# A change to a kernel

A Trainium2 kernel in raw Bass. Each change is traced through the code before it is run; then its result is given, and at the end why.

## The inputs

From the reference program:

~~~python
D_MODEL = 1024
BATCH = 1
SEQ = 512
DEPTH = 1
MIX_WIDTH = D_MODEL
HEAD_DIM = 64
ATT_WIDTH = MIX_WIDTH // 2
ATT_HEADS = ATT_WIDTH // HEAD_DIM
IDX_HEADS = 4
IDX_DIM = HEAD_DIM
TOPK_MAX = 256
Q_BLOCK = 128
ROPE_THETA = 10000.0
INDEXER_SCALE = (IDX_HEADS ** -0.5) * (IDX_DIM ** -0.5)
SSD_WIDTH = MIX_WIDTH - ATT_WIDTH
SSD_HEAD_DIM = 64
SSD_HEADS = SSD_WIDTH // SSD_HEAD_DIM
SSD_GROUPS = 2
D_STATE = 64
CONV_WIDTH = 4
CONV_CH = SSD_WIDTH + 2 * SSD_GROUPS * D_STATE
CHUNK = 128
N_GROUPS_MOE = 4
EXPERTS_PER_GROUP = 4
N_EXPERTS = N_GROUPS_MOE * EXPERTS_PER_GROUP
TOP_K_IN_GROUP = 2
EXPERT_FF = 256
ALPHA = (2 * DEPTH) ** 0.25
BETA = (8 * DEPTH) ** -0.25
LN_EPS = 1e-5
IN_SPLIT_SIZES = (ATT_WIDTH, HEAD_DIM, HEAD_DIM, IDX_HEADS * IDX_DIM, IDX_DIM, IDX_HEADS, SSD_WIDTH, CONV_CH, SSD_HEADS)
IN_WIDTH = sum(IN_SPLIT_SIZES)
IN_SPLIT_POINTS = tuple(int(v) for v in np.cumsum(IN_SPLIT_SIZES)[:-1])
BLOCK = 128
EPS = 1e-6
MLA_HEADS = 8
MLA_NOPE = 64
def setup_inputs(seed=0):
    out = dict(first_inputs(seed))
    for name, value in second_inputs(seed + 1).items():
        if name != "x":
            out[name + "_2"] = value
    return out
def setup_inputs(seed=0):
    import zlib
    import numpy as np
    out = dict(_drawn_inputs(seed))
    spreads = {}
    factors = {'conv_b': 2.947,
     'b_route_group': 4.511,
     'b_route_expert': 4.594,
     'norm_attn_2': 4.921,
     'b_gate_2': 14.94,
     'norm_ckv_2': 3.734,
     'q_norm_mla_2': 5.187,
     'k_norm_mla_2': 4.442,
     'q_norm_dil_2': 4.383,
     'k_norm_dil_2': 5.154,
     'b_router_group_2': 19.601,
     'b_router_expert_2': 30.57,
     'norm_ffn_2': 6.447}
    for name, (base, spread) in spreads.items():
        noise = np.random.default_rng([zlib.crc32(name.encode()), seed]).standard_normal(out[name].shape)
        drawn = base * np.exp(spread * noise) if base else spread * noise
        out[name] = jnp.asarray(drawn.astype(out[name].dtype))
    for name, factor in factors.items():
        out[name] = (out[name] * factor).astype(out[name].dtype)
    return out
~~~

## The kernel

This version passes the check below. Parts that the changes do not touch are left out, as marked.

~~~python
from contextlib import ExitStack, nullcontext
import numpy as np
import concourse.bass as bass
from concourse import mybir
F32 = mybir.dt.float32
BF16 = mybir.dt.bfloat16
F32R = mybir.dt.float32r
I32 = mybir.dt.int32
U32 = mybir.dt.uint32
ALU = mybir.AluOpType
ACT = mybir.ActivationFunctionType
AX = mybir.AxisListType.X
P = 128
SEQ = 512
TT = SEQ // P
DM = 1024
KD = DM // P
HD = 64
# ... lines 19 to 24 left out
CONV_W = 4
ALPHA = 2.0 ** 0.25
# ... lines 27 to 32 left out
E1, G1 = 16, 4
E2, G2 = 32, 4
S1, S2 = 96, 64
W_SLOTS = 4
# ... lines 37 to 43 stand in the diff
        ("b_gate", 2 * DM), ("norm_ffn", DM), ("b2", G2 + E2)]
VEC_AT = {}
_at = 0
# ... lines 47 to 67 left out
def constants():
# ... lines 69 to 100 left out
    own = k[:, None] - k[None, :]
# ... lines 102 to 104 left out
class Chain:
    def __init__(self, eng, sem, start=0):
        self.eng, self.sem, self.n = eng, sem, start
# ... lines 108 to 111 left out
class Core:
    def __init__(self, nc, ctx, d):
        self.nc, self.ctx, self.d = nc, ctx, d
        self.uid = 0
        self.held = ExitStack()
        self.held_sems = []
        self.gathered = [0] * (4 + 2 * TT)
        self.w_in = [ctx.enter_context(nc.semaphore(f"weights_in{i}")) for i in range(2)]
        self.chunks_loaded = 0
        self.gather_sems = [ctx.enter_context(nc.semaphore(f"gathered{i}")) for i in range(4 + 2 * TT)]
    def sem(self, name):
        self.uid += 1
        sem = self.held.enter_context(self.nc.semaphore(f"{name}_{self.uid}"))
        self.held_sems.append(sem)
        return sem
    def lasting_sem(self, name):
        return self.ctx.enter_context(self.nc.semaphore(name))
# ... lines 129 to 132 left out
    def sb(self, ctx, name, shape, dt=F32, side="left"):
        return ctx.enter_context(self.nc.sbuf_tensor(name, shape, dt, side=side))
    def ps(self, ctx, name, shape=(P, 512), dt=F32):
        return ctx.enter_context(self.nc.psum_tensor(name, list(shape), dt))
# ... lines 137 to 147 left out
    def load_chunk(self, sp, chunk):
        slot = self.chunks_loaded % 2
# ... lines 150 to 163 left out
def bc(ap, axis, n):
    shape = list(ap.shape)
    shape.insert(axis, n)
    return ap.unsqueeze(axis).broadcast_to(shape)
# ... lines 168 to 199 left out
def transpose_tiles(k, name, src, dst, blocks):
    nc = k.nc
    with ExitStack() as s:
# ... lines 203 to 205 left out
        with nc.Block() as block:
# ... lines 207 to 222 left out
            def _(act):
                for b in range(1, blocks, 2):
                    act.wait_ge(turned, b + 1)
                    w = dst(b).shape[0]
                    act.activation(dst(b), bank[0:w, b % 4, :], ACT.Copy).then_inc(copied[1], 1)
# ... lines 228 to 230 left out
FEW = HD + IDX_HEADS + SSD_HEADS
CONV_BLOCKS = 6
ROPE_BLOCKS = 8
def place_block1(k, ctx):
# ... lines 235 to 239 left out
    k.x1 = k.sb(k.ctx, "x_res", [P, TT, DM])
    k.row_stats = k.sb(k.ctx, "row_stats", [P, TT, 2, 6])
    k.logits = k.sb(k.ctx, "logits", [P, TT, G2 + E2])
    with ExitStack() as over:
        k.w1_over_rows = [k.sb(over, f"e2_w1_{i}", [P, KD * 2 * FF]) for i in (2, 3)]
    k.turned_rows(k.ctx, "xT")
    k.v = k.sb(ctx, "v1", [P, TT, FEW])
    k.ropeT = k.sb(ctx, "ropeT", [P, ROPE_BLOCKS, SEQ])
# ... lines 248 to 254 stand in the diff
def front(k, ctx):
    nc, d = k.nc, k.d
# ... lines 257 to 270 left out
        for tt in tiles:
            ins = dve.max(best[:, tt], scores[tt][:])
        step(ins)
        for tt in tiles:
# ... lines 275 to 278 left out
    with ExitStack() as s:
# ... lines 280 to 292 left out
        consts_in, small_in, vec_in = k.sem("consts_in"), k.sem("small_in"), k.sem("vec_in")
        x_in = [k.sem(f"x_in{i}") for i in range(4)]
# ... lines 295 to 304 left out
        dots, relued, used = k.sem("idx_dots"), k.sem("idx_relued"), k.sem("idx_used")
# ... lines 306 to 310 left out
        with nc.Block() as block:
# ... lines 312 to 336 left out
            def _(pe):
# ... lines 338 to 365 left out
                def sums():
# ... lines 367 to 459 left out
            def _(act):
# ... lines 461 to 491 left out
                for s in range(NB):
# ... lines 493 to 499 left out
                    elif s < CONV0 or s >= LATE0:
# ... lines 501 to 503 left out
                        act.activation(raw[:, r % 2, :], main[s % 4][:], ACT.Copy,
                                       scale=HD ** -0.5 if FIRST[s] < 4 else 1.0).then_inc(raw_ready, 1)
                        act.wait_ge(raw_ready, r + 1)
                        act.sem_inc(main_free, 1)
                    else:
# ... lines 509 to 515 left out
                        act.activation(acc[:, r % 2, :], main[s % 4][:], ACT.Copy,
                                       scale=k.convw[:, r, CONV_W - 1:CONV_W]).then_inc(main_free, 1)
# ... lines 518 to 552 left out
            def _(dve):
# ... lines 554 to 570 left out
                def add_score(u):
# ... lines 572 to 578 left out
                        ins = dve.scalar_tensor_tensor(sc, x, iw[:, tt, h:h + 1], sc, ALU.mult, ALU.add)
                    ins.then_inc(used, 1)
                    dve.wait_ge(used, u + 1)
# ... lines 582 to 588 stand in the diff
                for c in range(1, KD, 2):
                    dve.wait_ge(xh_ready, c + 1)
                    dve.tensor_tensor(k.xl[:, c], xT[:, c], k.xh[:, c].bitcast(F32), ALU.subtract).then_inc(xl_ready[1], 1)
                dve.wait_ge(consts_in, 16)
                dve.wait_ge(vec_in, 32)
# ... lines 594 to 639 left out
def attention(k, name, units, out, lanes=2, stats=None, sync=None, aside=None, retired=None, shared=False, fill=0):
# ... lines 641 to 646 left out
        per = 2 if w == P else 1
        groups.append(dict(first=j, w=w, per=per, seq=[j + lane + lanes * i for lane in range(lanes) for i in range(per)]))
# ... lines 649 to 657 left out
    with ExitStack() as s:
        probs = k.sb(s, f"{name}_probs", [P, NPROB, widest])
        pT = k.sb(s, f"{name}_pT", [P, 2, 512])
        own = stats is None
# ... lines 662 to 835 left out
        ms = k.sb(s2, "ssd_ms", [P, 4, TT])
# ... lines 837 to 957 left out
                    pool.tensor_tensor(At[:, u % 2], bc(k.c("after"), 1, 4), bc(A[:, c, 4 * g:4 * g + 4], 2, P),
                                       ALU.mult).then_inc(at_ready, 1)
# ... lines 960 to 1129 left out
def out_rows(k, name, src, xT, tmp, vecs, loads, router, lg, rows, finished, scale=None, gain_cols=None, early=None, over_rows=None, residual=None):
    nc, x1 = k.nc, k.x1
# ... lines 1132 to 1135 left out
    with ExitStack() as s:
        more = [k.sb(s, f"{name}_more_{x}", [P, 4, 512], F32R) for x in ("hi", "lo")]
# ... lines 1138 to 1145 left out
            k.sem(f"{name}_{n}") for n in ("vec_in", "wr_in", "wr_ready", "hi", "lo", "piece", "done0", "done1", "t_done",
                                           "split_hi", "split_lo", "taken0", "row_ready", "normed", "summed", "ms", "root",
                                           "x_turned", "xT_a", "xT_b", "logits", "step"))
# ... lines 1149 to 1154 left out
        with nc.Block() as block:
# ... lines 1156 to 1291 left out
            def _(dve):
# ... lines 1293 to 1320 left out
                def scaled(tt):
# ... lines 1322 to 1359 left out
def head_rms(k, ctx, name, count, head, then=None):
    H, D = head(0)[0].shape[2:]
    sq = k.sb(ctx, f"{name}_sq", [P, 2, H, D])
    ms, root, total = (k.sb(ctx, f"{name}_{n}", [P, TT, H]) for n in ("ms", "root", "total"))
    def first(dve, step, i):
        x, _, scale = head(i)
# ... lines 1366 to 1372 left out
        x, gain, _ = head(i)
        step(dve.reciprocal(total[:], root[:]))
        for tt in range(TT):
# ... lines 1376 to 1380 left out
def project(k, name, lhsT, chunks, evac, ahead=0, then=(), after=None, turn=None, aside=None, aside_act=None, load=None, ready=0, prefill=False):
# ... lines 1382 to 1390 left out
    with ExitStack() as s:
# ... lines 1392 to 1395 left out
        afters, first, middle, last = after or (0, None, None, None)
        hi_ready, lo_ready, piece_done, done, free, step_d = (
            k.sem(f"{name}_{x}") for x in ("hi", "lo", "piece", "done", "free", "step"))
        with nc.Block() as block:
# ... lines 1400 to 1419 left out
            def _(act):
                for i in range(n):
                    slot, round_ = (q0 + i) % 2, (q0 + i) // 2
# ... lines 1423 to 1491 left out
            def _(dve):
# ... lines 1493 to 1495 left out
                for i in range(n):
# ... lines 1497 to 1503 left out
                    if i < afters:
                        if first:
                            first(dve, step, i).then_inc(first_done, 1)
                        else:
                            dve.sem_inc(first_done, 1)
                        if last:
                            dve.wait_ge(middle_done, i + 1)
                            last(dve, step, i)
                            dve.sem_inc(finished, 1)
def expert_weights(k, name, ctx):
    w1 = [k.sb(ctx, f"{name}_w1_{i}", [P, KD * 2 * FF]) for i in range(W_SLOTS)]
    w2 = [k.sb(ctx, f"{name}_w2_{i}", [P, 2 * DM]) for i in range(W_SLOTS)]
    w1_in, w2_in = ([k.sem(f"{name}_{n}{i}") for i in range(W_SLOTS)] for n in ("w1", "w2"))
    return w1, w2, w1_in, w2_in
def first_loads(sp, weights, slots, w_gu, w_dn):
    w1, w2, w1_in, w2_in = weights
    for e in slots:
        sp.dma_start(w1[e][:], w_gu[e]).then_inc(w1_in[e], 16)
        sp.dma_start(w2[e][:], w_dn[e]).then_inc(w2_in[e], 16)
def route(k, name, E, G, S, lg, ctx, loads, retired, rows, x_in):
# ... lines 1524 to 1536 stand in the diff
        (group_max, group_sum, group_p, first_max, second_max, gap, gap_exp, pair_sum, share, key_max) = (
            k.sb(s, f"{name}_{n}", [P, TT]) for n in ("gmax", "gsum", "gp", "max1", "max2", "gap", "gapexp", "psum",
                                                      "share", "keymax"))
# ... lines 1540 to 1544 left out
        M, ones, before = (k.sb(s, f"{name}_{n}", shape, BF16) for n, shape in (("m", [P, TT, E]), ("ones", [P, P]),
                                                                              ("before", [P, P])))
        full = k.sb(s, f"{name}_full", [P, J])
        above = k.sb(s, f"{name}_above", [P, E, J])
        past = k.sb(s, f"{name}_past", [P, 2, TT, J])
# ... lines 1550 to 1557 stand in the diff
        rbank, totals, tbank, gbank = (k.ps(s, f"{name}_{n}") for n in ("rbank", "totals", "tbank", "gbank"))
        (step_d, diff_ready, exp_ready, m_ready, rank_done, oh_ready, tok_done, bits_ready, xg_ready, tok_ready, hot_ready,
         gates_done) = (
            k.sem(f"{name}_{n}") for n in ("step", "diff", "exp", "mready", "rank", "oh", "tok", "bits", "xg", "tokready",
                                           "hot", "gates"))
        with nc.Block() as block:
# ... lines 1564 to 1568 left out
            def _(pool):
# ... lines 1570 to 1576 left out
                for b in range(2):
                    pool.indirect_dma_start(k.xg[b][:], None, parts, bass.IndirectOffsetOnAxis(
                        ap=k.tok_of[:, b:b + 1], axis=0), bounds_check=GROUPS * SEQ - 1, oob_is_err=False).then_inc(x_in[b], 16)
            @block.tensor
            def _(pe):
# ... lines 1582 to 1590 left out
                for j in range(2 * TT):
                    i, tt = divmod(j, TT)
                    if tt == 0:
                        pe.wait_ge(oh_ready, i + 1)
                    for g in range(GROUPS):
# ... lines 1596 to 1609 stand in the diff
                act.activation(before[:], k.c("before"), ACT.Copy).then_inc(bits_ready, 1)
                act.activation(full[:], k.c("iota")[:, 1:J + 1], ACT.Copy, scale=float(S)).then_inc(bits_ready, 1)
                act.wait_ge(diff_ready, 1)
                act.activation(g_exp[:], g_diff[:], ACT.Exp).then_inc(exp_ready, 1)
                act.wait_ge(diff_ready, 2)
                act.activation(gap_exp[:], gap[:], ACT.Exp).then_inc(exp_ready, 1)
            @block.vector
            def _(dve):
# ... lines 1618 to 1665 left out
                for i in range(2):
                    step(dve.tensor_tensor(hot[:, i], bc(k.c("iota")[:, 0:NT], 1, TT), bc(tile[:, i], 2, NT), ALU.is_equal))
                    step(dve.tensor_tensor(ohj[:, i], hot[:, i], bc(k.c("tok"), 2, NT), ALU.mult))
                    dve.tensor_tensor(ohr[:, i], bc(k.c("iota")[:, 0:S], 1, TT), bc(r[:, i], 2, S),
                                      ALU.is_equal).then_inc(oh_ready, 1)
                dve.wait_ge(tok_done, 1)
                if GROUPS == 1:
                    ins = dve.tensor_scalar(k.tok_of[:], tbank[0:S, 0:NT], float(NO_TOKEN), None, ALU.add)
# ... lines 1674 to 1681 stand in the diff
                step(dve.tensor_copy(k.exp_of[:], tef[:]))
                step(dve.tensor_scalar(k.used[:], cum[0:1, E - 1:E], float(E), None, ALU.add))
                dve.wait_ge(exp_ready, 2)
                step(dve.reduce_sum(group_sum[:], g_exp[:], AX))
# ... lines 1686 to 1711 stand in the diff
        hTh, hTl = ([k.sb(s, f"{name}_hT_{x}{i}", [P, 2 * S], F32R) for i in range(2)] for x in ("hi", "lo"))
        y = [k.sb(s, f"{name}_y{i}", [S, DM]) for i in range(2)]
        xbank = [k.ps(s, f"{name}_xbank{i}") for i in range(2)]
        gbank, ubank = ([k.ps(s, f"{name}_{n}{i}") for i in range(2)] for n in ("gate", "up"))
        ybank = k.ps(s, f"{name}_ybank", (P, 1024))
        turn_banks = xbank, gbank
# ... lines 1718 to 1726 stand in the diff
                tile(0, b, surely)
            with eng.Fori(1, E // R) as i:
                for b in range(R):
                    tile(i, b, surely if b < R - 1 else perhaps)
            def extra(i, b):
                with eng.If(used > R * i + b):
# ... lines 1733 to 1735 left out
        def spare_tiles(eng, extra):
# ... lines 1737 to 1739 left out
            for b in range(NT % R):
                extra(NT // R, b)
        def w2_part(x, b, c, m=None):
            at = 4 * (b % 2) + 2 * c
# ... lines 1744 to 1751 stand in the diff
                used = sp.value_load(k.used[0:1, 0:1], min_val=E, max_val=NT)
                def load(e, i, b):
                    t = R * i + b
                    sp.wait_ge(gu_done, t - (R - 1))
                    sp.dma_start(w1[b][:], w_gu[bass.ds(e, 1)].rearrange("a p n -> (a p) n")).then_inc(w1_in[b], 16)
                    sp.wait_ge(w2_lo, t - (R - 1))
                    sp.dma_start(w2[b][:], w_dn[bass.ds(e, 1)].rearrange("a p n -> (a p) n")).then_inc(w2_in[b], 16)
                def extra(i, b):
                    with sp.If(used > R * i + b):
                        e = sp.value_load(k.exp_of[0:1, bass.ds(R * i + b - E, 1)], min_val=0, max_val=E - 1)
                        load(e, i, b)
# ... lines 1763 to 1768 stand in the diff
                with sp.If(used > E):
                    spare_tiles(sp, extra)
                tail.prefetch(sp)
            @block.gpsimd
            def _(pool):
                used = pool.value_load(k.used[0:1, 0:1], min_val=E, max_val=NT)
                def tile(i, b, more):
                    t = R * i + b
                    if not isinstance(t, int) or t >= 2:
                        pool.wait_ge(x_turned, t - 1)
                        pool.tensor_copy(idx[b % 2][:], k.tok_of[:, bass.ds(t, 1)]).then_inc(idx_ready, 1)
                        pool.wait_ge(idx_ready, t - 1)
# ... lines 1781 to 1791 stand in the diff
                def turn_x(t, b, n):
                    pe.wait_ge(x_in[b % 2], 16 * n + 16)
                    pe.wait_ge(xT_v, t)
                    pe.wait_ge(xT_s, t)
                    pe.sem_inc(x_seen, 1)
# ... lines 1797 to 1807 left out
                def down(t, b):
                    pe.wait_ge(w2_lo, t + 1)
                    pe.wait_ge(hT_ready, t + 1)
                    pe.wait_ge(y_v, t)
                    pe.wait_ge(y_s, t)
# ... lines 1813 to 1817 left out
                    ins.then_inc(y_done, 1)
# ... lines 1819 to 1838 left out
            def _(dve):
# ... lines 1840 to 1842 left out
                def copy_x(t, b):
                    dve.wait_ge(x_turned, t + 1)
                    if not isinstance(t, int) or t >= 2:
                        dve.wait_ge(gu_done, t - 1)
                    dve.tensor_copy(xT[b % 2][:, 0:XH], xbank[0][:, 0:XH]).then_inc(xT_v, 1)
                def take_y(i, b):
# ... lines 1849 to 1855 stand in the diff
                    with more(t + 1):
                        copy_x(t + 1, b + 1)
                    dve.wait_ge(w2_hi, t + 1)
                    dve.tensor_tensor(w2_part(k.xl, b, 0), w2[b][:].rearrange("p (q n) -> p q n", q=4),
                                      w2_part(k.xh, b, 0).bitcast(F32), ALU.subtract).then_inc(w2_lo, 1)
# ... lines 1861 to 1865 left out
                    if not isinstance(t, int) or t >= 2:
                        dve.wait_ge(y_done, t - 1)
# ... lines 1868 to 1877 left out
            def _(act):
                used = act.value_load(k.used[0:1, 0:1], min_val=E, max_val=NT)
                def copy_x(t, b):
                    act.wait_ge(x_turned, t + 1)
                    if not isinstance(t, int) or t >= 2:
                        act.wait_ge(gu_done, t - 1)
                    act.activation(xT[b % 2][:, XH:2 * XH], xbank[1][:, 0:XH], ACT.Copy).then_inc(xT_s, 1)
                def take_y(i, b):
                    t = R * i + b
# ... lines 1887 to 1896 stand in the diff
                    if not isinstance(t, int) or t >= 1:
                        act.wait_ge(hT_ready, t)
                    act.activation(sg[:], gbank[b % 2][:, 0:2 * S], ACT.Silu).then_inc(silu_ready, 1)
                    with more(t + 1):
                        copy_x(t + 1, b + 1)
                    act.wait_ge(w2_in[b], 16 * i + 16)
                    if not isinstance(t, int) or t >= 2:
                        act.wait_ge(y_done, t - 1)
                    act.activation(w2_part(k.xh, b, 0), w2[b][:].rearrange("p (q n) -> p q n", q=4),
                                   ACT.Copy).then_inc(w2_hi, 1)
# ... lines 1907 to 1915 left out
class Slots:
    def __init__(self, E, NT, slots, spares):
        self.of = [t % slots if t < E else (t - E) % spares for t in range(NT)]
        self.turn = [self.of[:t].count(self.of[t]) for t in range(NT)]
        self.last = [max([u for u in range(t) if self.of[u] == self.of[t]], default=None) for t in range(NT)]
def experts_moving(k, name, E, S, x_in, rows, w_gu, w_dn, out, weights, late):
    nc = k.nc
    w1, w2, w1_in, w2_in = weights
    NT, R = most_tiles(E, S), len(w1)
    slot = Slots(E, NT, R, 4)
    GROUPS = P // S
# ... lines 1927 to 1929 left out
    with ExitStack() as s:
# ... lines 1931 to 1934 left out
        hT = k.sb(s, f"{name}_hT", [P, 2 * S])
# ... lines 1936 to 1939 left out
        ybank = [k.ps(s, f"{name}_ybank{i}") for i in range(2)]
        XH = KD * S // 2
        y_out = [k.sem(f"{name}_yout{b}") for b in range(2)]
        (x_turned, xT_v, xT_s, gu_done, silu_ready, prod_ready, h_turned, hT_ready, y_done, y_s) = (
            k.sem(f"{name}_{n}") for n in ("x_turned", "xT_v", "xT_s", "gu", "silu", "prod", "h_turned", "hT", "y_done",
                                           "y_s"))
# ... lines 1946 to 1960 left out
        LATE = 4
# ... lines 1962 to 1965 left out
        sums = out.rearrange("t (m f) -> (t m) f", m=GROUPS)
        with nc.Block() as block:
# ... lines 1968 to 1987 left out
            def _(pool):
                used = pool.value_load(k.used[0:1, 0:1], min_val=E, max_val=NT)
                def put_y(t):
                    pool.wait_ge(y_s, t + 1)
                    if t >= 1:
                        pool.wait_ge(y_out[(t - 1) % 2], 16 * ((t - 1) // 2 + 1))
                    else:
                        pool.wait_ge(k.residual_out, 16 * TT)
                    pool.indirect_dma_start(sums, bass.IndirectOffsetOnAxis(ap=k.tok_of[:, t:t + 1], axis=0), y[t % 2][:],
                                            None, bounds_check=GROUPS * SEQ - 1, oob_is_err=False,
                                            compute_op=ALU.add).then_inc(y_out[t % 2], 16)
# ... lines 1999 to 2097 left out
            def _(act):
                used = act.value_load(k.used[0:1, 0:1], min_val=E, max_val=NT)
                def copy_x(t):
# ... lines 2101 to 2103 left out
                    act.activation(xT[t % 2][:, XH:2 * XH], xbank[1][:, 0:XH], ACT.Copy).then_inc(xT_s, 1)
                def take_y(t):
                    act.wait_ge(y_done, t + 1)
                    if t >= 2:
                        act.wait_ge(y_out[t % 2], 16 * (t // 2))
                    act.activation(y[t % 2][:], ybank[t % 2][0:U, :], ACT.Copy, scale=k.gate_of[:, t:t + 1]).then_inc(y_s, 1)
                def tile(t, more):
# ... lines 2111 to 2119 left out
                    if more is None:
                        take_y(t)
                    elif isinstance(more, Perhaps):
                        with act.If(used < t + 2):
# ... lines 2124 to 2158 stand in the diff
    def turn(self, pe, banks, idle):
        for tt in range(TT):
            if tt == TT - 1:
# ... lines 2162 to 2171 left out
        for _ in range(count):
            pe.matmul(idle[:], self.k.consts_b[:, 0:P], self.k.consts_b[:, 0:512], start=True, stop=True)
    def roots(self, act, banks):
        m = self.m
        def root(tt):
            act.wait_ge(self.var_ready, tt + 1)
            act.activation(m[:, 1, tt:tt + 1], m[:, 0, tt:tt + 1], ACT.Sqrt).then_inc(self.root, 1)
        def square(tt):
            act.wait_ge(self.x_done, tt + 1)
            act.activation(self.rows[2 * tt], self.k.x1[:, tt, :], ACT.Square, accum_out=m[:, 3, tt:tt + 1]).then_inc(
# ... lines 2182 to 2188 left out
        def high(tt):
# ... lines 2190 to 2192 left out
            for b in range(KD):
                act.activation(self.k.xh[:, b, tt * P:(tt + 1) * P], banks[tt % 2][b // 4][:, b % 4 * P:(b % 4 + 1) * P],
                               ACT.Copy, scale=self.gain[:, b:b + 1]).then_inc(self.hi_ready, 1)
        root(0)
        square(0)
        for tt in range(1, TT):
# ... lines 2199 to 2204 left out
    def add(self, dve, banks):
        k, m = self.k, self.m
        step, x = Chain(dve, self.step_d), k.x1
        def mean_square(tt):
            dve.wait_ge(self.squared, tt + 1)
            dve.tensor_scalar(m[:, 4, tt:tt + 1], m[:, 3, tt:tt + 1], 1.0 / DM, EPS, ALU.mult, ALU.add).then_inc(
# ... lines 2211 to 2214 left out
        def low(tt):
            cols = slice(tt * P, (tt + 1) * P)
            dve.wait_ge(self.hi_ready, KD * (tt + 1))
            for b in range(KD):
                ins = dve.scalar_tensor_tensor(k.xl[:, b, cols], banks[tt % 2][b // 4][:, b % 4 * P:(b % 4 + 1) * P],
# ... lines 2220 to 2232 stand in the diff
            dve.tensor_scalar(m[:, 0, tt:tt + 1], self.mv[:, tt, 1:2], LN_EPS, None, ALU.add).then_inc(self.var_ready, 1)
            if tt == 0:
                dve.wait_ge(self.vec_in, 48)
            step(dve.scalar_tensor_tensor(self.rows[2 * tt], x[:, tt, :], self.mv[:, tt, 0:1], self.vecs[:, 0, :],
# ... lines 2237 to 2239 left out
            dve.wait_ge(self.root, tt + 1)
            step(dve.reciprocal(m[:, 2, tt:tt + 1], m[:, 1, tt:tt + 1]))
            dve.scalar_tensor_tensor(x[:, tt, :], self.rows[2 * tt], m[:, 2, tt:tt + 1], self.vecs[:, 1, :],
                                     ALU.mult, ALU.add).then_inc(self.x_done, 1)
# ... lines 2244 to 2260 left out
def angles(k, dve, step, pi32, pos, work, cos, sin):
# ... lines 2262 to 2265 left out
    ang, turns, over = work
# ... lines 2267 to 2277 left out
def latent_projections(k, v, qT, kT):
# ... lines 2279 to 2286 left out
    with ExitStack() as s:
# ... lines 2288 to 2294 left out
        pi32, pos = k.sb(s, "pos_i", [P, TT], I32), k.sb(s, "pos_f", [P, TT])
# ... lines 2296 to 2324 left out
        with nc.Block() as block:
# ... lines 2326 to 2403 left out
            def _(pool):
# ... lines 2405 to 2415 left out
                C, S = bc(cos[:, 3], 1, 4), bc(sin[:, 3], 1, 4)
# ... lines 2417 to 2425 left out
            def _(act):
                def pieces(i, a, b):
                    slot, round_ = (first_chunk + i) % 2, (first_chunk + i) // 2
# ... lines 2429 to 2607 left out
        order = (3, 2, 1, 0)
        for tt in order:
# ... lines 2610 to 2618 left out
FOLD = 4
# ... lines 2620 to 2623 left out
def dilated_attention(k, ctx):
    nc, d = k.nc, k.d
    NG, NU = len(DIL), TT * 8
    with ExitStack() as s:
# ... lines 2628 to 2642 left out
        for turn, g in enumerate(DIL_ORDER):
            fold = DIL[g][1] > 1
            with ExitStack() as s1:
# ... lines 2646 to 2669 left out
                def store(sp, out_free, g=g):
                    rows = d["folded"][g - 1].rearrange("(l j) n -> l j n", j=FOLD)
# ... lines 2672 to 2684 left out
def merged_branches(k, ctx):
# ... lines 2686 to 2693 left out
    def weights(act):
# ... lines 2695 to 2712 left out
        for tt in range(TT):
# ... lines 2714 to 2722 left out
def second_block(k):
# ... lines 2724 to 2727 left out
    with ExitStack() as s:
# ... lines 2729 to 2733 left out
        with ExitStack() as s1:
# ... lines 2735 to 2746 left out
            merge, weights = merged_branches(k, s1)
            project(k, "gates", k.xs_lhs, columns(d["w_gates"], 512), add_bias, ahead=2,
                    then=columns(d["w_o_mla"], 512), after=(4, None, sigmoid, None), aside=merge, aside_act=weights, load=load_bias,
# ... lines 2750 to 2776 left out
        spare = k.w[:, 1 - (k.chunks_loaded - 2) % 2].rearrange("p c n -> p (c n)")
# ... lines 2778 to 2792 left out
    with ExitStack() as s:
# ... lines 2794 to 2797 left out
        weights = w1, w2, w1_in, w2_in
# ... lines 2799 to 2803 left out
        def late(sp):
# ... lines 2805 to 2807 left out
        route(k, "r2", E2, G2, S2, lg, s, rest_of_loads,
              k.retire(), d["rows"], k.gather_sems[2:4])
        w1.append([k.w1_over_consts, k.sb(s, "e2_w1_6b", [P, 3 * 2 * FF])])
        experts_moving(k, "e2", E2, S2, k.gather_sems[2:4], d["rows"], d["gu2"], d["dn2"], d["out"], weights, late)
def first_block(k):
    nc, d = k.nc, k.d
    with ExitStack() as s:
# ... lines 2815 to 2821 left out
        order = (2, 1, 0, 3)
        for tt in order:
# ... lines 2824 to 2830 left out
        def best_of_last(dve, st):
            n = st - (st + 1) // 4
            if st % 4 == 3 or n >= k.best_rounds:
                return
# ... lines 2835 to 2851 stand in the diff
        lg = k.logits[:, :, 0:G1 + E1]
        k.rows_stored = k.lasting_sem("r1_rows_stored")
        free = k.xbcT[:].rearrange("p c n -> p (c n)")
        gain, shift = free[:, 0:DM], free[:, DM:2 * DM]
        out_rows(k, "out1", cat, k.w[:, (k.chunks_loaded - 2) % 2], k.sz[:].rearrange("p (a t) n -> p a (t n)", a=2),
# ... lines 2857 to 2861 left out
    weights = expert_weights(k, "e1", s)
    with s:
# ... lines 2864 to 2871 stand in the diff
        k = Core(nc, ctx, d)
        first_block(k)
        second_block(k)
def lay_out(a):
# ... lines 2876 to 2883 left out
    rows = lambda m: m.reshape(-1, P, m.shape[1]).transpose(1, 0, 2)
    q, kk, vv, iq, ik, iw, z, xbc, dt = np.split(w, np.cumsum([512, 64, 64, 256, 64, 4, 512, 768]), axis=1)
    spare = np.zeros((DM, P - FEW), f)
# ... lines 2887 to 2893 left out
    def expert(wg, wu, wd, groups=1):
        E = wg.shape[0]
# ... lines 2896 to 2919 left out
def kernel(**inputs):
# ... lines 2921 to 2923 left out
    arrays = {f"in_{n}": m for n, m in lay_out(inputs).items()}
    d = {n[3:]: nc.dram_tensor(n, m.shape, mybir.dt.from_np(m.dtype), kind="ExternalInput").ap()
# ... lines 2926 to 2932 stand in the diff
    r = run_bass_kernel_spmd(nc, [arrays], core_ids=[0])
    return r.results[0]["out"].reshape(1, SEQ, DM)
~~~

## The check

Each version is built for the chip and then run in the instruction-level simulator with its race detector on. The run must end, and the outputs must be finite and agree with the reference within bounds. A version can fail by a data race, a semaphore race, a deadlock, NaN or inf, wrong values, a read of memory that it has not written, or a refusal by the build. The simulator fills memory that was never written with NaN and refuses most reads of bytes that still belong to an earlier tile.

## Change 1, to the kernel above

~~~diff
--- before.py
+++ after.py
@@ -37,7 +37,6 @@
 SLOTS_2 = 7
 def most_tiles(experts, slots):
     return experts + 2 * SEQ // slots
-SLOTS1, SLOTS2 = S1 * most_tiles(E1, S1), S2 * most_tiles(E2, S2)
 VECS = [("dt_bias", 8), ("a_log", 8), ("d_skip", 8), ("ssd_norm_w", 512), ("ln1_g", DM), ("ln1_b", DM),
         ("b1", G1 + E1), ("ln2_g", DM), ("ln2_b", DM), ("norm_attn", DM), ("norm_ckv", 256),
         ("q_norm_mla", 96), ("k_norm_mla", 96), ("q_norm_dil", 192), ("k_norm_dil", 192),
@@ -248,7 +247,6 @@
     k.sz = k.sb(ctx, "z", [P, TT, 512])
     k.xbcT = k.sb(ctx, "xbcT", [P, CONV_BLOCKS, SEQ])
     k.convw = k.sb(ctx, "convw", [P, CONV_BLOCKS, CONV_W + 1])
-    k.blank = k.sb(ctx, "blank", [P, 256])
 FIRST = (14, 7, 5, 6, 8, 9, 10, 11, 12, 13, 4, 0)
 LATER = (1, 2, 3)
 ROPED = 3
@@ -582,7 +580,6 @@
                     if h == IDX_HEADS - 1:
                         diag = scores[tt][:, tt * P:w]
                         step(dve.tensor_tensor(diag, diag, k.cb("causal_b"), ALU.add))
-                dve.memset(k.blank[:], 0.0)
                 dve.memset(padded[:, :, 0:CONV_W - 1], 0.0).then_inc(pad_zero, 1)
                 dve.wait_ge(wh_ready, 1)
                 dve.tensor_tensor(w_l[:, 0], w_t[:, 0], w_h[:, 0].bitcast(F32), ALU.subtract).then_inc(first_low, 1)
@@ -1524,13 +1521,11 @@
     nc = k.nc
     PG, NT, W = E // G, most_tiles(E, S), G + E
     J = -(-SEQ // S) - 1
-    k.gate = k.sb(ctx, f"{name}_gate", [P, 2, TT])
-    k.slot = k.sb(ctx, f"{name}_slot", [P, 2, TT], U32)
     GROUPS = 2 if 2 * S == P else 1
     k.tok_of = k.sb(ctx, f"{name}_tok_of", [GROUPS * S, NT], U32)
     parts = rows.rearrange("t (m f) -> (t m) f", m=GROUPS)
     k.xg = [k.sb(ctx, f"{name}_xg{i}", [GROUPS * S, DM // GROUPS]) for i in range(2)]
-    k.gate_of = k.sb(ctx, f"{name}_gate_of", [P, NT]) if GROUPS == 2 else None
+    k.gate_of = k.sb(ctx, f"{name}_gate_of", [GROUPS * S, NT])
     k.exp_of = k.sb(ctx, f"{name}_exp_of", [1, NT - E], I32)
     k.used = k.sb(ctx, f"{name}_used", [1, 1], I32)
     with ExitStack() as s:
@@ -1550,8 +1545,8 @@
         extra, cum, base, zero = (k.sb(s, f"{name}_{n}", [P, E]) for n in ("extra", "cum", "base", "zero"))
         cmp = k.sb(s, f"{name}_cmp", [1, NT - E, E])
         tef = k.sb(s, f"{name}_tef", [1, NT - E])
-        pos, q, over, tile, own, r, slotf = (k.sb(s, f"{name}_{n}", [P, 2, TT]) for n in ("pos", "q", "over", "tile",
-                                                                                         "own", "r", "slotf"))
+        pos, q, over, tile, own, r, gate = (k.sb(s, f"{name}_{n}", [P, 2, TT]) for n in ("pos", "q", "over", "tile",
+                                                                                        "own", "r", "gate"))
         ohr = k.sb(s, f"{name}_ohr", [P, 2, TT, S])
         ohj = k.sb(s, f"{name}_ohj", [P, 2, TT, NT])
         hot = k.sb(s, f"{name}_hot", [P, 2, TT, NT])
@@ -1596,14 +1591,13 @@
                         ins = pe.matmul(tbank[g * S:(g + 1) * S, 0:NT], ohr[:, i, tt, :], ohj[:, i, tt, :], start=(j == 0),
                                         stop=(j == 2 * TT - 1))
                 ins.then_inc(tok_done, 1)
-                if k.gate_of is not None:
-                    pe.wait_ge(hot_ready, 2)
-                    for j in range(2 * TT):
-                        i, tt = divmod(j, TT)
-                        for g in range(GROUPS):
-                            ins = pe.matmul(gbank[g * S:(g + 1) * S, 0:NT], ohr[:, i, tt, :], hot[:, i, tt, :], start=(j == 0),
-                                            stop=(j == 2 * TT - 1))
-                    ins.then_inc(gates_done, 1)
+                pe.wait_ge(hot_ready, 2)
+                for j in range(2 * TT):
+                    i, tt = divmod(j, TT)
+                    for g in range(GROUPS):
+                        ins = pe.matmul(gbank[g * S:(g + 1) * S, 0:NT], ohr[:, i, tt, :], hot[:, i, tt, :], start=(j == 0),
+                                        stop=(j == 2 * TT - 1))
+                ins.then_inc(gates_done, 1)
             @block.scalar
             def _(act):
                 act.activation(ones[:], k.c("ones"), ACT.Copy).then_inc(bits_ready, 1)
@@ -1674,8 +1668,6 @@
                 else:
                     ins = dve.tensor_scalar(k.tok_of[:], tbank[:, 0:NT], float(GROUPS), k.c("row_half"), ALU.mult, ALU.add)
                 ins.then_inc(tok_ready, 1)
-                step(dve.scalar_tensor_tensor(slotf[:], tile[:], float(S), r[:], ALU.mult, ALU.add))
-                step(dve.tensor_copy(k.slot[:], slotf[:]))
                 step(dve.tensor_tensor(cmp[:], bc(k.c("iota")[0:1, 0:NT - E], 2, E), bc(cum[0:1, :], 1, NT - E),
                                        ALU.is_ge))
                 step(dve.reduce_sum(tef[:], cmp[:], AX))
@@ -1686,26 +1678,26 @@
                 step(dve.reciprocal(group_p[:], group_sum[:]))
                 step(dve.tensor_scalar(pair_sum[:], gap_exp[:], 1.0, None, ALU.add))
                 step(dve.reciprocal(share[:], pair_sum[:]))
-                step(dve.tensor_tensor(k.gate[:, 0, :], share[:], group_p[:], ALU.mult))
-                step(dve.tensor_tensor(k.gate[:, 1, :], k.gate[:, 0, :], gap_exp[:], ALU.mult))
-                if k.gate_of is not None:
-                    for i in range(2):
-                        dve.tensor_tensor(hot[:, i], hot[:, i], bc(k.gate[:, i], 2, NT), ALU.mult).then_inc(hot_ready, 1)
-                    dve.wait_ge(gates_done, 1)
-                    step(dve.tensor_copy(k.gate_of[:], gbank[:, 0:NT]))
+                step(dve.tensor_tensor(gate[:, 0, :], share[:], group_p[:], ALU.mult))
+                step(dve.tensor_tensor(gate[:, 1, :], gate[:, 0, :], gap_exp[:], ALU.mult))
+                for i in range(2):
+                    dve.tensor_tensor(hot[:, i], hot[:, i], bc(gate[:, i], 2, NT), ALU.mult).then_inc(hot_ready, 1)
+                dve.wait_ge(gates_done, 1)
+                step(dve.tensor_copy(k.gate_of[:], gbank[0:GROUPS * S, 0:NT]))
     retired[0].close()
 class Perhaps:
     def __init__(self, eng, used):
         self.eng, self.used = eng, used
     def __call__(self, t):
         return self.eng.If(self.used > t)
-def experts(k, name, E, S, x_in, rows, w_gu, w_dn, out_rows, weights, late, tail):
+def experts(k, name, E, S, x_in, rows, w_gu, w_dn, sums, weights, late, tail):
     nc = k.nc
     NT, R = most_tiles(E, S), W_SLOTS
     w1, w2, w1_in, w2_in = weights
     with ExitStack() as s:
         xg = k.xg
-        idx = [k.sb(s, f"{name}_idx{i}", [S, 1], U32) for i in range(2)]
+        idx, y_idx = ([k.sb(s, f"{name}_{n}{i}", [S, 1], U32) for i in range(2)] for n in ("idx", "y_idx"))
+        y_gate = [k.sb(s, f"{name}_y_gate{i}", [S, 1]) for i in range(R)]
         xT = [k.sb(s, f"{name}_xT{i}", [P, KD * S]) for i in range(2)]
         sg = k.sb(s, f"{name}_sg", [P, 2 * S])
         prod = k.sb(s, f"{name}_prod", [P, 2 * S])
@@ -1718,9 +1710,9 @@
         XH = KD * S // 2
         y_out = [k.sem(f"{name}_yout{b}") for b in range(2)]
         (idx_ready, idx_seen, x_seen, x_turned, xT_v, xT_s, gate_done, gu_done, silu_ready, hT_ready, y_done, y_v, y_s,
-         w2_hi, w2_lo, step_d) = (
+         w2_hi, w2_lo, step_d, y_idx_ready, y_seen, y_gate_ready) = (
             k.sem(f"{name}_{n}") for n in ("idx", "idx_seen", "x_seen", "x_turned", "xT_v", "xT_s", "gate", "gu", "silu",
-                                           "hT", "y_done", "y_v", "y_s", "w2_hi", "w2_lo", "step"))
+                                           "hT", "y_done", "y_v", "y_s", "w2_hi", "w2_lo", "step", "y_idx", "y_seen", "y_gate"))
         def every_tile(eng, used, tile):
             surely, perhaps = lambda t: nullcontext(), Perhaps(eng, used)
             for b in range(R):
@@ -1744,8 +1736,11 @@
             return x[:, at:at + 4, :] if m is None else x[:, at + m, :]
         def before(i, b):
             return (i, b - 1) if b else (i - 1, R - 1)
+        def earlier(i, b, n):
+            return (i, b - n) if b >= n else (i - 1, b - n + R)
         def pair(i, b):
             return R // 2 * i + b // 2
+        LATE = R
         with nc.Block() as block:
             @block.sync
             def _(sp):
@@ -1763,6 +1758,7 @@
                 sp.wait_ge(x_in[0], 16)
                 first_loads(sp, weights, late, w_gu, w_dn)
                 tail.load(sp)
+                tail.begin(sp)
                 with sp.Fori(1, E // R) as i:
                     for b in range(R):
                         load(R * i + b, i, b)
@@ -1781,11 +1777,34 @@
                         pool.sem_inc(idx_seen, 1)
                         pool.indirect_dma_start(xg[b % 2][:], None, rows, bass.IndirectOffsetOnAxis(
                             ap=idx[b % 2][:], axis=0), bounds_check=SEQ - 1, oob_is_err=False).then_inc(x_in[b % 2], 16)
+                    if not isinstance(t, int) or t >= LATE:
+                        put_y(*earlier(i, b, LATE))
+                    pool.tensor_copy(y_gate[b][:], k.gate_of[:, bass.ds(t, 1)]).then_inc(y_gate_ready, 1)
+                    if isinstance(more, Perhaps):
+                        with pool.If(used < t + 2):
+                            for n in range(LATE - 1, -1, -1):
+                                put_y(*earlier(i, b, n))
+                def put_y(i, b):
+                    t = R * i + b
+                    pool.wait_ge(y_v, t + 1)
+                    pool.sem_inc(y_seen, 1)
+                    pool.wait_ge(y_s, t + 1)
+                    pool.sem_inc(y_seen, 1)
+                    pool.tensor_copy(y_idx[b % 2][:], k.tok_of[:, bass.ds(t, 1)]).then_inc(y_idx_ready, 1)
+                    pool.wait_ge(y_idx_ready, t + 1)
+                    pool.sem_inc(y_seen, 1)
+                    if isinstance(t, int) and t == 0:
+                        pool.wait_ge(tail.begun, 16 * TT)
+                    else:
+                        pool.wait_ge(y_out[(b + 1) % 2], 16 * (R // 2 * i + (b + 1) // 2))
+                        pool.sem_inc(y_seen, 1)
+                    pool.indirect_dma_start(sums, bass.IndirectOffsetOnAxis(ap=y_idx[b % 2][:], axis=0), y[b % 2][:],
+                                            None, bounds_check=SEQ - 1, oob_is_err=False,
+                                            compute_op=ALU.add).then_inc(y_out[b % 2], 16)
                 every_tile(pool, used, tile)
                 pool.wait_ge(y_out[0], 16 * ((used + 1) // 2))
                 pool.wait_ge(y_out[1], 16 * (used // 2))
                 pool.sem_inc(tail.stored, 1)
-                tail.gather(pool)
             @block.tensor
             def _(pe):
                 used = pe.value_load(k.used[0:1, 0:1], min_val=E, max_val=NT)
@@ -1849,7 +1868,8 @@
                     dve.wait_ge(y_done, R * i + b + 1)
                     if not isinstance(i, int) or R * i + b >= 2:
                         dve.wait_ge(y_out[b % 2], 16 * pair(i, b))
-                    dve.tensor_copy(y[b % 2][:, 0:512], ybank[0:S, 0:512]).then_inc(y_v, 1)
+                    dve.wait_ge(y_gate_ready, R * i + b + 1)
+                    dve.tensor_scalar(y[b % 2][:, 0:512], ybank[0:S, 0:512], y_gate[b][:], None, ALU.mult).then_inc(y_v, 1)
                 def tile(i, b, more):
                     t = R * i + b
                     step = one_by_one(t)
@@ -1887,10 +1907,8 @@
                     act.wait_ge(y_done, t + 1)
                     if not isinstance(t, int) or t >= 2:
                         act.wait_ge(y_out[b % 2], 16 * pair(i, b))
-                    act.activation(y[b % 2][:, 512:1024], ybank[0:S, 512:1024], ACT.Copy).then_inc(y_s, 1)
-                    act.wait_ge(y_s, t + 1)
-                    act.wait_ge(y_v, t + 1)
-                    act.dma_start(out_rows[bass.ds(t * S, S), :], y[b % 2][:]).then_inc(y_out[b % 2], 16)
+                    act.wait_ge(y_gate_ready, t + 1)
+                    act.activation(y[b % 2][:, 512:1024], ybank[0:S, 512:1024], ACT.Copy, scale=y_gate[b][:]).then_inc(y_s, 1)
                 def tile(i, b, more):
                     t = R * i + b
                     act.wait_ge(gate_done, t + 1)
@@ -2124,35 +2142,32 @@
                             take_y(t)
                 copy_x(0)
                 every_tile(act, used, tile)
-class CombineAndNorm:
-    def __init__(self, k, name, out_rows, room, scale, vecs, then):
-        self.k, self.out_rows, self.scale, self.then = k, out_rows, scale, then
+class SumsAndNorm:
+    def __init__(self, k, name, sums, room, scale, vecs, then):
+        self.k, self.sums, self.scale, self.then = k, sums, scale, then
         self.rows = [room[j // 4][:, j % 4 * DM:(j % 4 + 1) * DM] for j in range(2 * TT)]
-        self.row_in, self.row_base = k.gather_sems[4:], list(k.gathered[4:])
+        self.begun, self.row_in = k.lasting_sem(f"{name}_begun"), [k.lasting_sem(f"{name}_row{tt}") for tt in range(TT)]
         self.vecs, self.gain, self.mv, self.m = vecs
-        (self.stored, self.scaled, self.used, self.step_d, self.vec_in, self.var_ready, self.root, self.x_done, self.squared,
+        (self.stored, self.scaled, self.step_d, self.vec_in, self.var_ready, self.root, self.x_done, self.squared,
          self.ms_ready, self.root_ms, self.inv_ready, self.h_ready, self.turned, self.hi_ready, self.lo_ready) = (
-            k.sem(f"{name}_{n}") for n in ("stored", "scaled", "used", "step", "vecs", "var", "root", "x", "squared", "ms",
+            k.sem(f"{name}_{n}") for n in ("stored", "scaled", "step", "vecs", "var", "root", "x", "squared", "ms",
                                            "root_ms", "inv", "h", "turned", "hi", "lo"))
         self.store = None
-        for j in range(2 * TT):
-            k.gathered[4 + j] += 16
     def load(self, sp):
         for i, n in enumerate(("ln2_g", "ln2_b")):
             sp.dma_start(self.vecs[:, i, :], self.k.vec(n)).then_inc(self.vec_in, 16)
         sp.dma_start(self.gain[:], self.k.d["attn_gain_t"]).then_inc(self.vec_in, 16)
+    def begin(self, sp):
+        for tt in range(TT):
+            sp.wait_ge(self.scaled, tt + 1)
+            sp.dma_start(self.sums[tt * P:(tt + 1) * P, :], self.k.x1[:, tt, :]).then_inc(self.begun, 16)
     def prefetch(self, sp):
         sp.wait_ge(self.stored, 1)
-        sp.wait_ge(self.row_in[3], self.row_base[3] + 16)
+        for tt in range(TT):
+            sp.dma_start(self.k.x1[:, tt, :], self.sums[tt * P:(tt + 1) * P, :]).then_inc(self.row_in[tt], 16)
         for chunk in self.then:
             self.k.load_chunk(sp, chunk)
         sp.wait_ge(self.vec_in, 48)
-    def gather(self, pool):
-        pool.wait_ge(self.stored, 1)
-        for j in range(2 * TT):
-            tt, i = divmod(j, 2)
-            pool.indirect_dma_start(self.rows[j], None, self.out_rows, bass.IndirectOffsetOnAxis(
-                ap=self.k.slot[:, i, tt:tt + 1], axis=0)).then_inc(self.row_in[j], 16)
     def scale_rows(self, act):
         for tt in range(TT):
             act.activation(self.k.x1[:, tt, :], self.k.x1[:, tt, :], ACT.Copy, scale=self.scale).then_inc(self.scaled, 1)
@@ -2220,13 +2235,7 @@
                                                self.gain[:, b:b + 1], k.xh[:, b, cols].bitcast(F32), ALU.mult, ALU.subtract)
             ins.then_inc(self.lo_ready, 1)
         for tt in range(TT):
-            dve.wait_ge(self.scaled, tt + 1)
-            for i in range(2):
-                j = 2 * tt + i
-                dve.wait_ge(self.row_in[j], self.row_base[j] + 16)
-                dve.scalar_tensor_tensor(x[:, tt, :], self.rows[j], k.gate[:, i, tt:tt + 1], x[:, tt, :],
-                                         ALU.mult, ALU.add).then_inc(self.used, 1)
-                dve.wait_ge(self.used, j + 1)
+            dve.wait_ge(self.row_in[tt], 16)
             for half in range(2):
                 step(row_stats(dve, k.row_stats[:, tt], x[:, tt, :], half))
             step(dve.bn_aggr(self.mv[:, tt, :], k.row_stats[:, tt, :, :].rearrange("p a b -> p (a b)")))
@@ -2835,17 +2844,12 @@
             k.best_round(dve, Chain(dve, bias_step, 2 * n))
             if n == k.best_rounds - 1:
                 k.last_biases(dve).then_inc(bias_ready, 1)
-        blank_out, x_nat_in = k.sem("blank_out"), k.sem("x_nat_in")
+        x_nat_in = k.sem("x_nat_in")
         def load_beside(sp, out_free):
             for chunk in columns(d["w_out"], 512):
                 k.load_chunk(sp, chunk)
             sp.dma_start(k.x1[:], d["x_nat"]).then_inc(x_nat_in, 16)
             sp.wait_ge(x_nat_in, 16)
-            first = min(E1 * S1, E2 * S2)
-            spare = d["slots"][first:, :].rearrange("(n p) (a f) -> n p a f", p=P, f=256)
-            for i in range(spare.shape[0]):
-                sp.dma_start(spare[i], bc(k.blank[:], 1, DM // 256)).then_inc(blank_out, 16)
-            sp.wait_ge(blank_out, 16 * spare.shape[0])
         attention(k, "dsa", units, lambda g: att[:, order[g], :].rearrange("p (h d) -> p h d", h=8),
                   sync=load_beside, aside=best_of_last, retired=retired, shared=True)
         cat = lambda tt, b: att[:, tt, b * P:(b + 1) * P] if b < 4 else k.y[:, tt, (b - 4) * P:(b - 3) * P]
@@ -2864,8 +2868,8 @@
         vecs = (k.sb(s, "ln2_vecs", [P, 2, DM]), k.sb(s, "attn_gain_t", [P, KD]), k.sb(s, "ln2_mv", [P, TT, 2]), k.sb(s, "ln2_m", [P, 7, TT]))
         route(k, "r1", E1, G1, S1, lg, s, lambda sp: first_loads(sp, weights, range(2), d["gu1"], d["dn1"]), retired,
               d["rows"], k.gather_sems[0:2])
-        experts(k, "e1", E1, S1, k.gather_sems[0:2], d["rows"], d["gu1"], d["dn1"], d["slots"][0:SLOTS1, :], weights,
-                range(2, W_SLOTS), CombineAndNorm(k, "c1", d["slots"][0:SLOTS1, :], weights[0][2:4], ALPHA, vecs,
+        experts(k, "e1", E1, S1, k.gather_sems[0:2], d["rows"], d["gu1"], d["dn1"], d["sums"], weights,
+                range(2, W_SLOTS), SumsAndNorm(k, "c1", d["sums"], weights[0][2:4], ALPHA, vecs,
                                                   mla_chunks(d)[0:2]))
 def program(nc, d):
     with ExitStack() as ctx:
@@ -2926,7 +2930,7 @@
          for n, m in arrays.items()}
     d["consts_b"] = d["consts_b"].bitcast(BF16)
     d["rows"] = nc.dram_tensor("token_rows", (SEQ, DM), F32, kind="Internal").ap()
-    d["slots"] = nc.dram_tensor("slot_rows", (max(SLOTS1, SLOTS2), DM), F32, kind="Internal").ap()
+    d["sums"] = nc.dram_tensor("expert_sums", (SEQ, DM), F32, kind="Internal").ap()
     d["folded"] = nc.dram_tensor("folded_rows", (2, SEQ, 528), F32, kind="Internal").ap()
     d["out"] = nc.dram_tensor("out", (SEQ, DM), F32, kind="ExternalOutput").ap()
     program(nc, d)
~~~

### Trace

1. Inventory, in diff order.
   - The constants `SLOTS1, SLOTS2` go. `k.blank`, its memset and the `blank_out` DMAs go.
   - `route`: `k.gate` and `k.slot` go. A local `gate [128,2,4]` is added, and `k.gate_of` is always built, with `GROUPS * S` rows. The `gbank` matmuls become unconditional.
   - `experts`: adds `y_idx` (2 buffers), `y_gate` (R buffers), semaphores `y_idx_ready`, `y_seen`, `y_gate_ready`, and `earlier` with `LATE = R`. `tail.begin(sp)` and `put_y` on gpsimd are new, and the store from ACT goes. `take_y` now scales by `y_gate[b]`.
   - `SumsAndNorm`: x1 is stored to `sums` under `begun`, tiles are accumulated into `sums`, and x1 is reloaded under `row_in[tt]`.
   - DRAM `slots` is replaced by `sums (512, 1024)`.

2. Shapes in `route` for block 1. E=16 and S=96, so NT = 16 + 1024//96 = 26 and GROUPS = 1. The matmul writes `gbank[0:96, 0:26]` with 8 matmuls in one group, start at j=0 and stop at j=7. The copy reads `gbank[0:96, 0:26]` into `k.gate_of [96, 26]`, after `gates_done`. `hot` is rewritten only by the DVE after `tok_done`, in place, and read by PE after `hot_ready` reaches 2. The token matmuls read `ohj`, not `hot`, so no hazard appears. For block 2, GROUPS*S = 128, as before.

3. `y_gate[b]`. Pool copies `k.gate_of[:, t]` (96 x 1) into `y_gate[b]` (96 x 1), then increments `y_gate_ready`. The readers wait for `y_gate_ready` >= t+1. Can tile 4 overwrite slot 0 under a reader? Tile 4 first runs `put_y` for tile 0, which waits `y_v` >= 1 and `y_s` >= 1, both attached to the reading instructions. The reuse is closed. A `[P,1]` scalar operand is legal on both engines.

4. `y_idx[b % 2]`. Tile t writes it while the DMA of t-2 may still read it? `put_y` of t-1 waited on the other parity's `y_out` for t-2 before issuing, and Pool runs `put_y` in order. For t=4, b=0: `y_out[1]` >= 16*2 = 32, meaning tiles 1 and 3 are finished. For t=3, b=3: `y_out[0]` >= 16*(0+2) = 32, tiles 0 and 2. Each accumulate is ordered after its predecessor.

5. Does the late put stall the pipeline? `take_y` of tile 2 waits `y_out[0]` >= 16*pair = 16, the DMA of tile 0, which Pool issues within tile 4 after `x_turned` >= 3. That is tile 2's own rows turned, which come before its y. In general `take_y(t)` needs `put_y(t-2)`, issued in Pool's tile t+2 behind `x_turned` >= t+1. At the last tile t = used-1, `pool.If(used < t + 2)` issues the four left over, n = 3..0. No cycle shows here.

6. `tail.begin(sp)` waits `scaled` four times before SP loads further weights. The call of `scale_rows` on ACT is in lines left out, so its position cannot be judged here.

7. The start of the sums. `begin` issues four DMAs `self.sums[...] <- self.k.x1[:, tt, :]`, each adding 16 to `begun`. The first accumulate must come after all four, and the code meant for this is `if isinstance(t, int) and t == 0: pool.wait_ge(tail.begun, 16 * TT)`. With which arguments is `put_y` called for tile 0?
   - `every_tile` peels only `tile(0, b, surely)` for b = 0..3. There t = 0, 1, 2, 3 are Python ints, so `t >= LATE` (4) is false and no `put_y` follows. `more` is `surely`, not a `Perhaps`, so the flush is not traced either.
   - The next call is inside `with eng.Fori(1, E // R) as i`. With b=0, `earlier(i, 0, 4)` gives `(i - 1, 0)`. Here i is the loop's runtime value, and `t = R * (i - 1) + 0` is an expression, not an int. The surrounding code relies on the same distinction in `if not isinstance(t, int) or t >= 2`.
   - So for tile 0 the else branch is emitted: `pool.wait_ge(y_out[(0 + 1) % 2], 16 * (R // 2 * i + (0 + 1) // 2))`, with the inner i equal to 0. The threshold is 16 * 0 = 0 and passes at once.
   
   The `begun` wait is never emitted: every other `put_y` call also has a runtime i, or belongs to spare tiles with t >= 16 - 3.

8. Does another line order the `begin` stores before the tile 0 accumulate? In the printed lines `begun` appears only in its definition, its increment and that untraced wait. SP goes on to `load(...)`, which waits `gu_done` and `w2_lo` and never the stores. Pool's `put_y(0)` waits `x_turned`, `y_v`, `y_s` and `y_idx_ready`. Even if ACT scaled x1 before its `take_y`, that would order only the scaling, not the later DMA out of x1. The Trainium skill's DMA page states that DMAs are not ordered by engine or queue, that only the full completion semaphore shows the data landed, and that an accumulate beside a plain write of the same bytes can lose one. Here one is issued from SP and the other from gpsimd. The plain store and the accumulate on `sums` are therefore unordered.

9. A second consequence. `prefetch` waits `stored`, then writes `k.x1[:, tt, :]` from `sums`. `stored` follows the `y_out` counts and no wait for `begun`, so the `begin` reads of x1 and writes of `sums` are likely unordered with this reload too. It would be met later than step 7's pair.

10. Remaining points. Padding slots carry `NO_TOKEN` and are dropped by `bounds_check=SEQ - 1, oob_is_err=False`. Each routed pair has a slot, and one tile holds one expert's tokens, so indices within one DMA are distinct. `add` waits `row_in[tt]` >= 16, one DMA per semaphore. Removing the two-gather sum is matched by the accumulation, and the gates multiply in `take_y`. `rows[2 * tt]` keep their use as scratch.

11. Weighing. Step 7 holds on every schedule: the ordering edge is absent from the instruction stream, though the stores may in practice land long before the first accumulate, leaving values right. A race detector should report the store to `sums` against the accumulate of tile 0. A hang through the hidden position of `scale_rows` remains possible but unsupported. The forecast is a data race in DRAM.

Verdict before the run: it fails with a data race (chance of passing: 8 in 100).

### Result

The version failed with a data race.

~~~text
RaceCondition: Single-core race (core 0)
READ(expert_sums) without proper synchronization with prior op WRITE(expert_sums) that updates c1_begun to 16, but this READ only waited on c1_begun >= 0. Both are SDMA packets (numbered per (queue, engine) ring, over the whole run, in the order their producers registered them): prior is packets on HWDGE queue of SP (qSPDynamicHW) engines 0,1,2,3,4,5,6,7,8,9,10,11,12,13,14,15 (#47 on engine 0); current is packet #5 on SWDGE queue 0 (qPoolDynamic) engine 0: different DMA queues, and nothing but a waited semaphore orders packets across queues. Remedy: wait the earlier DMA's semaphore before issu [cut]
Prior Instruction I-3118 :  SP DMACopy wait:S[c1_scaled_135]>=1 out=[dt.float32@expert_sums_set:[[1024, 128], [1, 1024]]] in=[dt.float32@x_res_set:[[4096, 128], [1, 1024]]] queue=qSPDynamicHW mode=Copy oob_is_err=True cce_op=AluOpType.bypass single_packet=False ant_dge_precooked=True  update:S[c1_begun]+=16
Current Instruction I-3475 :  PL DMACopy out=[dt.float32@expert_sums_set:[[1024, 512], [1, 1024]]] in=[dt.float32@e1_y0_set:[[1024, 96], [1, 1024]], dt.uint32@e1_y_idx0_set:[[1, 96], [1, 1]], R[Pool_val_511_3473]] queue=qPoolDynamic mode=Copy oob_is_err=False cce_op=AluOpType.add single_packet=False ant_dge_precooked=False  update:S[e1_yout0_149]+=16
~~~

## Trying a fix

Step 7 found it: `c1_begun >= 0` is the missing `tail.begun` wait. I-3118 is the `begin` store after `c1_scaled` >= 1; I-3475 adds `e1_y0` into `expert_sums`. `put_y` needs an emitted wait for 64, which step 8 needs too.

~~~diff
--- before.py
+++ after.py
@@ -1794,9 +1794,8 @@
                     pool.wait_ge(y_idx_ready, t + 1)
                     pool.sem_inc(y_seen, 1)
-                    if isinstance(t, int) and t == 0:
-                        pool.wait_ge(tail.begun, 16 * TT)
-                    else:
-                        pool.wait_ge(y_out[(b + 1) % 2], 16 * (R // 2 * i + (b + 1) // 2))
-                        pool.sem_inc(y_seen, 1)
+                    pool.wait_ge(tail.begun, 16 * TT)
+                    pool.sem_inc(y_seen, 1)
+                    pool.wait_ge(y_out[(b + 1) % 2], 16 * (R // 2 * i + (b + 1) // 2))
+                    pool.sem_inc(y_seen, 1)
                     pool.indirect_dma_start(sums, bass.IndirectOffsetOnAxis(ap=y_idx[b % 2][:], axis=0), y[b % 2][:],
                                             None, bounds_check=SEQ - 1, oob_is_err=False,
~~~

Every `put_y` now waits for `begun` at 64, the full count of the four stores, before its accumulate. `stored` follows that wait, so the reload of x1 is ordered as well. The count is never reset in the printed lines, so repeated waits pass. A hang needs `scale_rows` to sit on ACT behind work that needs Pool's first put, which is unlikely. A second fault in the late puts or the reload, hidden by the early stop, is the larger risk. Chance of passing: 84 in 100.

The patched version stopped with an error in the simulator.

~~~text
RuntimeError: Attempt to update semaphore #179 w_o_mla_piece_298 but it's being used by a software dma
~~~

### A second try, on top of the first

The reported race no longer shows: the first patch's wait was emitted, and the run now reaches block 2 and meets another fault that the race hid. The message says that semaphore #179, held there as `w_o_mla_piece_298`, is updated although a software DMA uses it. Change 1 moved the increments of `y_out` in `experts` from ACT's store to Pool's `indirect_dma_start` in `put_y`, but still takes both from `k.sem`, whose numbers are handed back when `held` retires. `project` later takes `f"{name}_{x}"` with "piece" from the same pool, likely receiving one of those numbers. Pool's gathers use `k.gather_sems`, which last in `ctx`. A repair can keep both `y_out` semaphores out of reuse; `k.lasting_sem` does so. In `experts_moving` the same line serves the last phase, so it stays.

~~~diff
--- before.py
+++ after.py
@@ -1709,5 +1709,5 @@
         turn_banks = xbank, gbank
         XH = KD * S // 2
-        y_out = [k.sem(f"{name}_yout{b}") for b in range(2)]
+        y_out = [k.lasting_sem(f"{name}_yout{b}") for b in range(2)]
         (idx_ready, idx_seen, x_seen, x_turned, xT_v, xT_s, gate_done, gu_done, silu_ready, hT_ready, y_done, y_v, y_s,
          w2_hi, w2_lo, step_d, y_idx_ready, y_seen, y_gate_ready) = (
~~~

The two semaphores that Pool's accumulates raise now belong to `ctx`, so no later phase can be given their numbers. Counts and waits in `experts` stay as they were. The cost is two semaphores fewer for block 2, which may exhaust the supply in a phase with many of them. A later fault that this stop hid, such as wrong values, is also possible, but block 2's own code is almost unchanged. Chance of passing: 84 in 100.

The patched version passed the check.

The passing run confirms both hunks together. The first alone had ended the race, and neither was run on a chip. The patch cures both faults. After tile 0's put the wait for `begun` is already met and adds no order. It gives up two semaphore numbers for block 2. That `held` hands numbers back rests on left-out lines, and that #179 had been one of the `y_out` numbers is inferred from the change that let the run pass; the message names only the later holder. `experts_moving` could need the same change if a later phase were given its `y_out` numbers.

## Why change 1 failed

As the first message puts it for this pair, across queues nothing but a waited semaphore orders the two DMAs, and a plain write that lands inside an accumulate is lost. That rule comes from the first message and the Trainium skill's DMA page. Before the change each tile stored its own rows of `slots`. Only the blank stores wrote some of those rows too, and SP waited for them under `blank_out`.

The second rule comes from the second message: a semaphore that is still being used by a software DMA may not be updated by another user, so in this kernel `y_out` must not return to the pool as it did. Before the change `y_out` in `experts` was raised by ACT's `dma_start`, and Pool's gathers used the lasting `k.gather_sems`.

On a chip values in `sums` could be lost in the same way; it was not run there.

The trace in hindsight. Step 7 decided the race: peeled tiles make no put, and tile 0's put arrives with a runtime index and a zero threshold. Step 8 rightly found no other ordering line.

A false detail, harmless to the finding, is in step 7: "spare tiles with t >= 16 - 3". Spare tile 16 calls `put_y` for 16 - 4 = 12, so the bound is 12, not 13.

Step 6 rested on left-out lines. The first message shows a `begin` store past its wait on `scaled`, and the patched version ended, so the possible hang of steps 6 and 11 is settled in the simulator.

Step 9's second fault is not real in the failing version, for `sums` either: the weight loads of tiles 4 to 15 follow the `begin` stores in SP's one queue, each engine's increment lands after its earlier writes, PE waits for `w1_in`, and its `gu_done` reaches SP before the reload. Its x1 half is false for a second reason too. The stores and the reload go through SP's one queue with the same shape, so each row of x1 stays in one ring, where a later write comes after an earlier read. In the patched version `begun` also precedes the first accumulate, then `y_out`, then `stored`.

The trace missed the second fault that the runs showed. Step 1 noted that the store from ACT goes, and step 4 followed the counts of `y_out`, but no step asked what happens to those semaphores after `experts`, once Pool's DMA raises them.

To carry over. When a first-iteration wait is guarded by `isinstance(t, int) and t == 0` and the work is delayed by some tiles, check that a peeled iteration actually traces the call for tile 0, and evaluate the runtime branch's threshold for that tile. When a DMA moves to gpsimd, check also whether its semaphore is handed to a later phase.
